# A change to a kernel

A Trainium2 kernel in raw Bass. Each change is traced through the code before it is run; then its result is given, and at the end why.

## The inputs

From the reference program:

~~~python
D_MODEL = 1024
BATCH = 1
SEQ = 512
DEPTH = 2
DEC_BATCH = 1
DEC_SEQ = 64
PAST_LEN = 128
CHUNK = 64
Q_BLOCK = 128
DSA_Q_BLOCK = 32
NORM_EPS = 1e-6
SUBLN_EPS = 1e-5
N_EVEN = (DEPTH + 1) // 2
N_ODD = DEPTH // 2
MLA_HEADS = 8
MLA_NOPE = 128
MLA_ROPE = 64
MLA_V = 128
Q_LORA = 384
KV_LORA = 256
ROPE_THETA = 10000.0
MLA_SCALE = (MLA_NOPE + MLA_ROPE) ** -0.5
DIFF_HEADS = 8
DIFF_DIM = 64
DIFF_SCALE = DIFF_DIM ** -0.5
DIFF_QK = DIFF_HEADS * 2 * DIFF_DIM
DSA_HEADS = 8
DSA_DIM = 128
DSA_W = DSA_HEADS * DSA_DIM
DSA_SCALE = DSA_DIM ** -0.5
IDX_HEADS = 8
IDX_DIM = 64
IDX_SCALE = IDX_DIM ** -0.5 * IDX_HEADS ** -0.5
DSA_TOPK = 256
NUM_BUCKETS = 32
MAX_DISTANCE = 128
REL_HEADS = 8
D_FF = -(-8 * D_MODEL // (3 * 256)) * 256
IN_EVEN = Q_LORA + KV_LORA + MLA_ROPE + 3 * DIFF_QK
SPLIT_EVEN = [Q_LORA, Q_LORA + KV_LORA, Q_LORA + KV_LORA + MLA_ROPE,
              Q_LORA + KV_LORA + MLA_ROPE + DIFF_QK, Q_LORA + KV_LORA + MLA_ROPE + 2 * DIFF_QK]
~~~

The reference program's inputs, by name, type and shape:

~~~text
x_prompt: float32 [1, 512, 1024]
x_sample: float32 [1, 64, 1024]
cache_mla_ckv: float32 [1, 1, 128, 256]
cache_mla_kpe: float32 [1, 1, 128, 64]
cache_diff_k: float32 [1, 1, 128, 8, 128]
cache_diff_v: float32 [1, 1, 128, 8, 128]
cache_dsa_k: float32 [1, 1, 128, 8, 128]
cache_dsa_v: float32 [1, 1, 128, 8, 128]
cache_dsa_kidx: float32 [1, 1, 128, 64]
g_attn_even: float32 [1, 1024]
w_in_even: float32 [1, 1024, 3776]
g_q_lora: float32 [1, 384]
w_q_up: float32 [1, 384, 1536]
g_kv_lora: float32 [1, 256]
w_kv_up: float32 [1, 256, 2048]
lambda_q1: float32 [1, 64]
lambda_k1: float32 [1, 64]
lambda_q2: float32 [1, 64]
lambda_k2: float32 [1, 64]
g_diff_subln: float32 [1, 128]
w_out_even: float32 [1, 2048, 1024]
g_attn_odd: float32 [1, 1024]
w_in_odd: float32 [1, 1024, 3656]
w_out_odd: float32 [1, 1024, 1024]
rel_bias_table: float32 [32, 8]
g_ffn: float32 [2, 1024]
w_gate: float32 [2, 1024, 2816]
w_up: float32 [2, 1024, 2816]
w_down: float32 [2, 2816, 1024]
g_final: float32 [1024]
~~~

## The kernel

This version passes the check below. Parts that the changes do not touch are left out, as marked.

~~~python
import math
from contextlib import ExitStack
import numpy as np
import concourse.bass as bass
from concourse import mybir
F32 = mybir.dt.float32
F32R = mybir.dt.float32r
BF16 = mybir.dt.bfloat16
ALU = mybir.AluOpType
ACT = mybir.ActivationFunctionType
P = 128
D = 1024
DT = D // P
SEQ, DEC, PAST = 512, 64, 128
CHUNK = 64
NT = SEQ + DEC
HALF = NT // 2
NK = NT + PAST
KHALF = NK // 2
QT = SEQ // P
TOK_TILES = QT + 1
NORM_EPS, SUBLN_EPS = 1e-6, 1e-5
HEADS = 8
HD = 128
Q_LORA, KV_LORA, ROPE = 384, 256, 64
QLT, KLT = Q_LORA // P, KV_LORA // P
MLA_SCALE = (HD + ROPE) ** -0.5
DIFF_DIM = 64
DIFF_SCALE = DIFF_DIM ** -0.5
DSA_SCALE = HD ** -0.5
IDX_DIM = 64
IDX_SCALE = IDX_DIM ** -0.5 * HEADS ** -0.5
LAM_INIT = 0.8 - 0.6 * math.exp(-0.3 * 0)
BUCKETS, MAX_DISTANCE = 32, 128
TOPK_PROMPT = min(256, SEQ // 4)
# ... lines 36 to 41 stand in the diff
EVEN_LAT = Q_LORA + KV_LORA + ROPE
ODD_IDX = 3 * HEADS * HD
UNIT = 8 * P
# ... lines 45 to 50 left out
BIAS_W = SEQ + DEC + PAST
# ... lines 52 to 56 left out
    def add(self, *name):
        self.index[name] = len(self.names)
        self.names.append(name)
    def at(self, *name):
        return self.index[name]
    def made(self, *name):
        return self.index[name] + 1
# ... lines 64 to 74 left out
def finished_pair(h):
    first = 0 if h < 16 else 16
# ... lines 77 to 97 left out
def out_tile(h, s):
    first = 0 if h < 16 else 16
# ... lines 100 to 135 left out
def build(nc, a, outs, scratch):
    units, acc, tr, sc, jobs = Order(), Order(), Order(), Order(), Order()
# ... lines 138 to 149 left out
    def group(*name, use=None):
        acc_pair[name] = use if use is not None else 1 - acc_pair.get(acc.names[-1] if acc.names else None, 1)
        acc.add(*name)
        acc_prev[name] = last_user.get(acc_pair[name])
        last_user[acc_pair[name]] = acc.made(*name)
    def scores(name, bank, last={}):
# ... lines 156 to 272 left out
    prods, copies, sums, mixes, seven_hi, seven_lo, hidden = (Order() for _ in range(7))
    def first_pair(part):
        return 0 if part else PLAIN
    def plan_pairs(layer, part):
        n, c0 = PARTS[part], first_pair(part)
        def add(order, what, c):
            order.add(what, layer, part, c)
# ... lines 280 to 291 left out
        for c in range(c0, n + 1):
# ... lines 293 to 337 left out
            if this:
                if c + 1 < n and (before or part):
                    add(seven_lo, "WG", c + 1)
                add(seven_lo, "S4", c)
                if c + 1 < n:
# ... lines 343 to 348 stand in the diff
            group("g", layer, m, use=0 if m else 3)
            unit("u", layer, m, end=("u", layer, m), splits_next=m == 0)
            group("u", layer, m, use=1)
        for part, n in enumerate(PARTS):
# ... lines 353 to 359 stand in the diff
            for m in range(DT):
                if m + AHEAD < DT or part == len(PARTS) - 1:
                    begins.append((("d", layer, part, m), units.at("d", layer, part, m), set(units.names)))
    for name in ("gain", "gv", "vrow"):
        group(name, use=1)
    KV_LATS, Q_LATS = (QLT, QLT + 1), (0, 1, 2)
    EARLY_LATS = 3
    LATS = KV_LATS + Q_LATS
    for i in KV_LATS:
        unit("lat", i, end=("lat", i))
        group("lat", i, use=KV_LATS.index(i))
    unit("kp", end=("kp",))
    SIDE = 0
    for i in Q_LATS:
        unit("lat", i, end=("lat", i))
        if i == 1:
            group("krow", use=SIDE)
# ... lines 377 to 403 left out
    for some in (EARLY_TILES, LATE_TILES):
        for i in range(HEADS // 2):
            for t in some:
                for m in range(2):
                    scores(("i", t, 2 * i + m), 2 * (t % 2 == 0) + m)
    for g in (16, 17):
        for w in "qkv":
            unit(w, g, end=(w, g))
            group(w, g)
# ... lines 413 to 415 left out
    tr.add("kc", 16)
    for h in LAYER_HEADS[1]:
# ... lines 418 to 428 stand in the diff
    unit_dmas[("kp",)] = 3
    for n in units.names:
# ... lines 431 to 436 left out
    def any_slot(n):
        if n[0] in ("q", "k", "v", "wo"):
            first = 6 if n[0] == "wo" else 8
            return first <= n[1] and (n[0] == "wo" or n[1] not in (16, 17))
        return n[0] in ("g", "u", "d")
    ffn_slots = [[], []]
    for n in units.names:
        if n[0] == "d" and n[3] == 0:
            for c in range(first_pair(n[2]), PARTS[n[2]]):
# ... lines 446 to 481 left out
    with ctx:
        base = (nc.sbuf_base + 63) // 64 * 64
        cursor = [base]
        def at(name, shape, dt, offset):
            return nc.alloc_sbuf_tensor_at(name, shape, dt, offset=offset)
# ... lines 487 to 499 left out
        X = sb("X", [P, DT, NT])
# ... lines 501 to 505 left out
        (raw, wh, wl), e = overlay(own, ("RAW3", [P, UNIT], F32), ("WH3", [P, UNIT], F32R), ("WL3", [P, UNIT], F32R))
# ... lines 507 to 509 left out
        RSTD = sb("RSTD", [P, NT])
        sq_off = cursor[0]
        SQ, SACC = sb("SQ", [P, NT]), sb("SACC", [P, NT])
        IDN, ONES = sb("IDN", [P, P]), sb("ONES", [P, P])
        IDB = sb("IDB", [P, P], BF16)
        NG = 5 * DT + QLT + KLT + 1
        GV = sb("GV", [P, NG])
# ... lines 517 to 519 left out
        STAT = sb("STAT", [P, 2, 8])
        RS = sb("RS", [P, 2, 8])
        SEED = sb("SEED", [P, 1])
# ... lines 523 to 532 left out
        second = cursor[0]
# ... lines 534 to 585 left out
        (G, SG, U, HF, TC), e = overlay(
            shared, ("G", [P, 2, NT], F32), ("SG", [P, 2, NT], F32), ("U", [P, 2, NT], F32), ("HF", [P, 2, NT], F32),
            ("TC", [P, 3, HALF], F32))
        (HH,), end6 = overlay(e, ("HH", [P, PARTS[0], 2, NT], F32R))
# ... lines 590 to 593 left out
        (YX,), e = overlay(end6, ("YX", [P, DT, NT], F32))
        assert e <= end7
        (YT, RT), e = overlay(shared, ("YT", [P, TOK_TILES, D], F32), ("RT", [P, TOK_TILES], F32))
# ... lines 597 to 602 left out
        S, T = [SS[:, 0:512], SS[:, 512:1024]], [TT[:, 0:512], TT[:, 512:1024]]
        BANKS = S + T
        PAIRS = ACC + [SS, TT]
        def sem(name):
            return ctx.enter_context(nc.semaphore(name))
        raw_in = [sem(f"raw_in{i}") for i in range(SLOTS_ALL)]
        w_hi, w_lo, w_lo_pool = sem("w_hi"), sem("w_lo"), sem("w_lo_pool")
        acc_done, acc_free = sem("acc_done"), sem("acc_free")
        t_done, t_free = sem("t_done"), sem("t_free")
        s_done, s_free = sem("s_done"), sem("s_free")
        job_hi, job_lo = sem("job_hi"), sem("job_lo")
        pe_hi, pe_lo = sem("pe_hi"), sem("pe_lo")
        x_in = [sem(f"x_in{i}") for i in range(XPARTS)]
        id_in, g_in, c_in, b_in, lam_in, rope_in, cc_in = (
            sem(n) for n in ("id_in", "g_in", "c_in", "b_in", "lam_in", "rope_in", "cc_in"))
        x_turned, x_taken, kp_done, kp_taken = (sem(n) for n in ("x_turned", "x_taken", "kp_done", "kp_taken"))
        qg_hi, v_st, v_ld = sem("qg_hi"), sem("v_st"), sem("v_ld")
        corners = sem("corners")
        bias_in, kc_in, kc_pool, vc_in = [sem(f"bias_in{i}") for i in range(2)], sem("kc_in"), sem("kc_pool"), sem("vc_in")
        kf_out, vf_out, lat_out, kif_out, y_out = (sem(n) for n in ("kf_out", "vf_out", "lat_out", "kif_out", "y_out"))
        keys_made = sem("keys_made")
        chain = sem("dve_chain")
        y_made = sem("y_made")
        Y_MADE = {"q": 1, "k": 2, "v": 3}
        tail_out, tail_hi, tail_lo = sem("tail_out"), sem("tail_hi"), sem("tail_lo")
        setup_c, setup_d = sem("setup_c"), sem("setup_d")
        xg_hi, xg_lo, sq_done, sacc = sem("xg_hi"), sem("xg_lo"), sem("sq_done"), sem("sacc")
        sum_done, sum_read, inv_done, rt_done, rows_done, rstd_done = (
            sem(n) for n in ("sum_done", "sum_read", "inv_done", "rt_done", "rows_done", "rstd_done"))
        lat_sq, sq_added, qg_lo = sem("lat_sq"), sem("sq_added"), sem("qg_lo")
        exp_done, sum_inverse, p_scaled, p_mixed = sem("exp_done"), sem("sum_inverse"), sem("p_scaled"), sem("p_mixed")
        pt_hi = sem("pt_hi")
        b_sq, rb_sqrt = sem("b_sq"), sem("rb_sqrt")
        sco_done, late_weighed, late_sco, sel_done = (sem(n) for n in ("sco_done", "late_weighed", "late_sco", "sel_done"))
        kidx_hi, kidx_lo = sem("kidx_hi"), sem("kidx_lo")
        prod_done, copy_done, sum_made, mix_made = (sem(n) for n in ("prod_done", "copy_done", "sum_made", "mix_made"))
        s7_hi, s7_lo, x_added = sem("s7_hi"), sem("s7_lo"), sem("x_added")
        xf_first, xf_second, xd_made, tb_hi, tb_lo = (
# ... lines 641 to 647 stand in the diff
        def pair(n):
            return PAIRS[acc_pair[acc.names[n]]]
        def raw_keys(g):
# ... lines 651 to 655 left out
        def halves(t):
            return t[:, :].rearrange("p (b c) -> p b c", b=2)[:, :, 0:HALF]
        def khalves(t):
            return t[:, :].rearrange("p (b c) -> p b c", b=2)[:, :, 0:KHALF]
        def two(t, n=HALF):
# ... lines 661 to 667 left out
        def rows_of(t):
            return P if t < QT else DEC
# ... lines 670 to 701 left out
        GOFF = {0: 0, 1: DT, 2: 2 * DT, 3: 3 * DT, 4: 4 * DT}
        GQ, GKV, GS = 5 * DT, 5 * DT + QLT, 5 * DT + QLT + KLT
        XFIN = DT
        block = ctx.enter_context(nc.Block())
        @block.sync
        def _(sp):
# ... lines 708 to 710 left out
            def unit_loads(name):
# ... lines 712 to 726 left out
                if w in ("q", "k", "v") and kind_of(g) != "mla":
                    src, first = (w_even, EVEN_LAT) if kind_of(g) == "diff" else (w_odd, 0)
# ... lines 729 to 742 left out
            def load_unit(*name):
# ... lines 744 to 751 left out
                if name[0] == "pe":
                    wq = a["w_q_up"][0]
                    half = ROPE // 2
                    for k in range(QLT):
                        rows = wq[k * P:(k + 1) * P, :].rearrange("p (h c) -> p h c", c=HD + ROPE)
# ... lines 757 to 956 left out
        def sum_bank(c):
            return ACC[0][:, 512 * (c % 2):512 * (c % 2) + HALF]
        def late_bank(c):
            return ACC[1][:, 512 * (c % 2):512 * (c % 2) + HALF]
        def blocks_of(layer, what):
            i, first = {"A11": (0, 0), "A12": (0, 1), "S1": (1, 0), "S2": (1, 1), "S3": (2, 0), "S4": (2, 1), "A22": (3, 0),
                        "WG": (0, 0), "S12": (1, 0)}[what]
            slot, n = ffn_slots[layer][i], 2 if what in ("WG", "S12") else 1
            c = slice(first * BLOCK, (first + n) * BLOCK)
            return WH[slot][:, c], WL[slot][:, c]
        def raw_blocks(layer, part, c):
            rg, ru = RAW[slot_of["G", layer, part, c]], RAW[slot_of["U", layer, part, c]]
            return rg[:, 0:BLOCK], rg[:, BLOCK:UNIT], ru[:, 0:BLOCK], ru[:, BLOCK:UNIT]
# ... lines 970 to 982 stand in the diff
        def _(pe):
            def open_pair(*name):
                if acc_prev[name]:
                    pe.wait_ge(acc_free, acc_prev[name])
                return pair(acc.at(*name))
            def unit_ready(*name):
                pe.wait_ge(*lo_made(name))
                return WH[slot_of[name]], WL[slot_of[name]]
            def k_tile(out, wh, wl, col, m, xh, xl, first, last, width=HALF):
                lh, ll = wh[:, col:col + m], wl[:, col:col + m]
                for part, (left, right) in enumerate(((lh, xh), (lh, xl), (ll, xh))):
                    for b in range(2):
                        ins = pe.matmul(out[0:m, 512 * b:512 * b + width], left, right[:, b * width:(b + 1) * width],
                                        start=(first and part == 0), stop=(last and part == 2))
                return ins
            def token_sums(out, source):
# ... lines 999 to 1007 left out
            def norm_sum(i):
# ... lines 1009 to 1015 left out
                pe.wait_ge(sacc, XFIN * i + XFIN)
                token_sums(S[0], SACC).then_inc(sum_done, 1)
# ... lines 1018 to 1020 left out
            def project_x(name, wname, k0, k1, norm, m=P, stride=P):
                out = open_pair(*name) if k0 == 0 else pair(acc.at(*name))
                wh, wl = unit_ready(*wname)
# ... lines 1024 to 1062 left out
            def latent_tile(i, m):
                wh, wl = unit_ready("lat", i)
# ... lines 1065 to 1067 left out
            first, second = KV_LATS
# ... lines 1069 to 1091 left out
            wh, wl = unit_ready("kp")
# ... lines 1093 to 1247 left out
            def first_half(p, m, low):
# ... lines 1249 to 1255 left out
                for left in (wh,) if low else (wh, wl):
                    for b in range(2):
                        right = (MIXl if low else MIXh)[:, 0, b * HALF:(b + 1) * HALF]
                        pe.matmul(out[:, 512 * b:512 * b + HALF], left[:, cols], right, start=(left is wh and not low), stop=False)
            def second_half(p, m, low, b):
                wh, wl = unit_ready("wo", p, m // 4)
                out, cols = pair(acc.at("wo", p, m)), slice(4 * P + (m % 4) * P, 4 * P + (m % 4 + 1) * P)
# ... lines 1263 to 1268 left out
                for left in (wh,) if low else (wh, wl):
                    right = (MIXl if low else MIXh)[:, 1, b * HALF:(b + 1) * HALF]
# ... lines 1271 to 1320 left out
            def seven_product(what, layer, part, c):
                left, right, out, first = {
# ... lines 1323 to 1329 left out
                for k in range(4):
                    if isinstance(right, int):
                        xh, xl = TB[:, right, 0, k, :], TB[:, right, 1, k, :]
                    else:
                        cols = slice(right[1] * HALF, (right[1] + 1) * HALF)
# ... lines 1335 to 1348 left out
            def cycle(layer, part, c):
                norm, c0 = 2 * layer + 1, first_pair(part)
                here = (layer, part, c)
                pe.wait_ge(s7_lo, seven_lo.made("WG", *here))
# ... lines 1353 to 1368 left out
                pe.wait_ge(s7_lo, seven_lo.made("S12", *here))
                pe.wait_ge(copy_done, copies.made("t1", *here))
                seven_product("P6", *here)
# ... lines 1372 to 1375 left out
                seven_product("P5", *here)
                pe.wait_ge(s7_lo, seven_lo.made("S3", *here))
                pe.wait_ge(copy_done, copies.made("t2", *here))
                seven_product("P7", *here)
            def down_tiles(layer, part, m, k0, k1):
                wh, wl = unit_ready("d", layer, part, m)
                out = pair(acc.at("d", layer, part, m))
                for k in range(k0, k1):
                    pe.wait_ge(h_lo, hidden.made(layer, part, k))
# ... lines 1385 to 1414 stand in the diff
            def down(layer, part):
                n = PARTS[part]
                last = (layer, part, n - 1)
                open_pair("d", layer, part, 0)
                pe.wait_ge(sum_made, sums.made("c11", *last))
                pe.wait_ge(s7_lo, seven_lo.made("S4", *last))
                down_tiles(layer, part, 0, 0, 2)
                sum_done_product(*last)
                last_product(*last)
                down_tiles(layer, part, 0, 2, n - 1)
                open_pair("d", layer, part, 1)
                pe.wait_ge(s7_lo, seven_lo.made("S12", *last))
                pe.wait_ge(mix_made, mixes.made("S4", *last))
                down_tiles(layer, part, 1, 0, n - 1)
# ... lines 1429 to 1446 stand in the diff
                def plain(w, m, k0, k1):
                    project_x((w, layer, m), (w, layer, m), k0, k1, norm)
                plain("g", 0, 0, 6)
# ... lines 1450 to 1457 left out
                for part, n in enumerate(PARTS):
# ... lines 1459 to 1500 left out
            def index_dots(t, i):
# ... lines 1502 to 1506 left out
                for c0, c1, k0 in spans:
                    kc = slice(k0, k0 + c1 - c0)
                    for part, (left, right) in enumerate(((QIh, KIh), (QIh, KIl), (QIl, KIh))):
                        for m in range(2):
                            rows = slice(IDX_DIM * m, IDX_DIM * (m + 1))
# ... lines 1512 to 1538 left out
            pe.transpose(out[:, 0:P], KIC[:, :], IDN[:, :]).then_inc(t_done, 1)
# ... lines 1540 to 1567 left out
            pe.wait_ge(s_free, sc.made("i", QT, HEADS - 1))
            cached_keys_turned(16)
            prepare(17, "k", 0, DT)
# ... lines 1571 to 1600 stand in the diff
        def _(act):
            def unit_hi(name):
                n = unit_cols[name]
# ... lines 1604 to 1608 left out
                act.activation(WH[slot][:, 0:n], RAW[slot][:, 0:n], ACT.Copy).then_inc(w_hi, 1)
# ... lines 1610 to 1612 left out
            def rotated_even_hi(g):
# ... lines 1614 to 1616 left out
                act.activation(QPE[0:ROPE, :], rotated(g)[0:ROPE, :], ACT.Copy).then_inc(pe_hi, 1)
            def rotated_odd_hi(g):
# ... lines 1619 to 1621 left out
                act.activation(QPO[ROPE:P, :], rotated(g)[ROPE:P, :], ACT.Copy).then_inc(pe_hi, 1)
            def job(*name):
# ... lines 1624 to 1632 left out
                act.activation(hi, src, ACT.Copy).then_inc(job_hi, 1)
            def x_tile(m, norm, gcol, x_made):
                act.wait_ge(*x_made)
                if norm < 4:
                    act.activation(XGh[:, m, :], X[:, m, :], ACT.Copy, scale=GV[:, gcol + m:gcol + m + 1]).then_inc(xg_hi, 1)
# ... lines 1638 to 1701 left out
            def exponents(h, t):
# ... lines 1703 to 1708 left out
                for m in range(maps(h)):
                    act.wait_ge(s_free, sc.made("s", h, t, m))
                    act.activation(PR[m][0:r, n % 2, 0:w], SX[m][0:r, 0:w], ACT.Exp, bias=STAT[0:r, n % 2, m:m + 1],
                                   scale=-1.0, accum_out=STAT[0:r, n % 2, 4 + m:5 + m]).then_inc(exp_done, 1)
# ... lines 1713 to 1813 left out
            def take_projection(what):
# ... lines 1815 to 1820 left out
                act.activation(two(dst), halves(pair(acc.at(what, 17))), ACT.Copy,
                               scale=DSA_SCALE / DIFF_SCALE if what == "q" else 1.0).then_inc(acc_free, 1)
# ... lines 1823 to 1927 left out
                    hidden_hi(layer, part, 1)
            def take_plain_up(layer, m):
# ... lines 1930 to 1942 stand in the diff
                for k in range(4, DT):
                    act.activation(XF[:, k, :], X[:, k, :], ACT.Copy,
                                   scale=GV[:, GOFF[norm - 1] + k:GOFF[norm - 1] + k + 1]).then_inc(xf_second, 1)
# ... lines 1946 to 1956 left out
                for part, n in enumerate(PARTS):
# ... lines 1958 to 1961 left out
                    last_part = part == len(PARTS) - 1
                    for m in range(DT):
                        if m >= 2 and ("d", layer, part, m) in splits:
                            begin("d", layer, part, m)
                        if m == 6 and not last_part:
                            seven_high("WG", layer, part + 1, 0)
# ... lines 1968 to 1975 stand in the diff
                                act.activation(XGh[:, m, :], X[:, m, :], ACT.Copy,
                                               scale=GV[:, GOFF[norm] + m:GOFF[norm] + m + 1]).then_inc(xg_hi, 1)
                            act.wait_ge(sacc, XFIN * norm + m)
                            act.activation(SQ[:, :], X[:, m, :], ACT.Square).then_inc(sq_done, 1)
# ... lines 1980 to 2001 left out
            def late_relus(i):
                for n in range(4 * i, 4 * i + 4):
# ... lines 2004 to 2014 left out
                    act.activation(PR[hh % 2][0:r, 0, 0:w], SX[hh % 2][0:r, 0:w], ACT.Copy,
                                   scale=WIDX[0:r, t, hh:hh + 1]).then_inc(late_weighed, 1)
# ... lines 2017 to 2019 left out
            act.activation(KIh[IDX_DIM:2 * IDX_DIM, 0:NT], YK[0:IDX_DIM, 0:NT], ACT.Copy).then_inc(kidx_hi, 1)
            job("qi", 0)
            act.wait_ge(t_done, tr.made("kic"))
            act.activation(KIh[:, NT:NK], T[tr.at("kic") % 2][:, 0:P], ACT.Copy).then_inc(pt_hi, 1)
# ... lines 2024 to 2046 left out
            act.dma_start(outs["dsa_kidx_sample"], KIF[0:DEC, QT, 0:IDX_DIM]).then_inc(kif_out, 16)
# ... lines 2048 to 2052 left out
            take_projection("k")
            take_projection("v")
            for h in LAYER_HEADS[1]:
# ... lines 2056 to 2070 stand in the diff
            def link(ins):
                steps[0] += 1
                ins.then_inc(chain, 1)
                dve.wait_ge(chain, steps[0])
# ... lines 2075 to 2086 left out
            def evacuate(name, write):
                dve.wait_ge(acc_done, acc.made(*name))
                write(pair(acc.at(*name))).then_inc(acc_free, 1)
# ... lines 2090 to 2093 left out
            def x_lo(m, norm):
                gcol = GOFF[norm] + m
                dve.wait_ge(xg_hi, XFIN * norm + m + 1)
                dve.scalar_tensor_tensor(out=XGl[:, m, :], in0=X[:, m, :], scalar=GV[:, gcol:gcol + 1],
                                         in1=XGh[:, m, :].bitcast(F32), op0=ALU.mult, op1=ALU.subtract).then_inc(xg_lo, 1)
            def inverse_means(sums, column, width, eps, read, inverted):
# ... lines 2100 to 2104 left out
                dve.reciprocal(means, means).then_inc(inverted, 1)
# ... lines 2106 to 2127 left out
            dve.tensor_copy(GV[:, 0:DT], pair(acc.at("gain"))[:, 0:DT]).then_inc(acc_free, 1)
# ... lines 2129 to 2189 left out
            def query_rstd():
                rows = pair(acc.at("qrow"))[:, 0:NT]
# ... lines 2192 to 2465 left out
            def mix(what, layer, part, c):
                here, c0 = (layer, part, c), first_pair(part)
# ... lines 2468 to 2503 left out
            def add_up(what, layer, part, c):
                here, q, n = (layer, part, c), c % 2, hidden.made(layer, part, c)
# ... lines 2506 to 2525 left out
            def token_sum(layer, i):
                first, second = slice(0, HALF), slice(HALF, NT)
# ... lines 2528 to 2546 left out
            def cycle(layer, part, c):
# ... lines 2548 to 2570 left out
                if this:
# ... lines 2572 to 2575 left out
                    if not before and not part:
                        token_sum_lo(layer, 3, 1)
                    seven_low("S4", layer, part, c)
# ... lines 2579 to 2599 stand in the diff
                link(dve.tensor_tensor(SQB[:, 0:2, :], SQB[:, 0:2, :], SQB[:, 2:4, :], ALU.add))
                dve.tensor_tensor(SACC[:, :], SQB[:, 0, :], SQB[:, 1, :], ALU.add).then_inc(sacc, XFIN)
            def ffn(layer):
# ... lines 2603 to 2605 left out
                for k in range(4):
                    dve.tensor_scalar(XF[:, k, :], X[:, k, :], GV[:, GOFF[norm - 1] + k:GOFF[norm - 1] + k + 1], None,
# ... lines 2608 to 2614 left out
                evacuate(("g", layer, 0), times(G[:, 0, :], RSTD))
# ... lines 2616 to 2628 left out
                for part, n in enumerate(PARTS):
# ... lines 2630 to 2633 left out
                    last_part = part == len(PARTS) - 1
                    for m in range(DT):
# ... lines 2636 to 2641 left out
                        if m == 7 and not last_part:
                            seven_low("S12", layer, part + 1, 0)
                        tmp = G[:, m % 2, :]
# ... lines 2645 to 2654 stand in the diff
                        dve.tensor_tensor(X[:, m, :], tmp, X[:, m, :], ALU.add).then_inc(x_added, 1)
                        if last_part and norm < 4 and m:
                            x_lo(m - 1, norm)
                        if last_part and norm == 4:
                            dve.wait_ge(x_added, down_made(layer, part, m))
                            dve.tensor_scalar(YX[:, m, :], X[:, m, :], GV[:, GOFF[4] + m:GOFF[4] + m + 1], None,
                                              ALU.mult).then_inc(y_done, 1)
# ... lines 2662 to 2738 left out
            for t in EARLY_TILES:
                dve.wait_ge(sco_done, scored.made(t, HEADS - 1))
                link(dve.memset(score_of(t)[0:CHUNK, keys_of(t) - CHUNK:], BIG))
# ... lines 2742 to 2752 left out
            for h in LAYER_HEADS[1]:
                attention(h)
            tail(23, 3)
# ... lines 2756 to 2780 stand in the diff
                for name in splits[place]:
                    if by_pool(name):
# ... lines 2783 to 2788 left out
                pool.wait_ge(job_hi, jobs.made(*name))
                pool.tensor_tensor(lo, src, hi.bitcast(F32), ALU.subtract).then_inc(job_lo, 1)
# ... lines 2791 to 2797 stand in the diff
                        pool.wait_ge(sacc, n)
                        pool.tensor_tensor(SACC[:, :], SACC[:, :], squares_of(norm, m), ALU.add).then_inc(sacc, 1)
            pool.memset(ONES[:, :], 1.0).then_inc(setup_c, 1)
# ... lines 2801 to 2809 left out
            for i, lam in enumerate(("lambda_q1", "lambda_k1", "lambda_q2", "lambda_k2")):
                pool.dma_start(LV[:, i, :], bass.AP(a[lam].tensor, 0, [[0, P], [1, DIFF_DIM]])).then_inc(lam_in, 16)
            add_squares(0)
            first, second = KV_LATS
            pool.wait_ge(lat_sq, KLT)
            pool.tensor_tensor(SQL[:, first, :], SQL[:, first, :], SQL[:, second, :], ALU.add).then_inc(sq_added, 1)
# ... lines 2816 to 2822 left out
            def load_bias(h):
# ... lines 2824 to 2828 left out
                for row, rows, c0, n, at_0 in ((0, P, 0, SEQ - CHUNK, P - 1), (CHUNK, CHUNK, SEQ - CHUNK, CHUNK, SEQ - 1 + CHUNK),
# ... lines 2830 to 2832 left out
                    pool.dma_start(MH[h % 2][row:row + rows, c0:c0 + n], src).then_inc(bias_in[h % 2], 16)
# ... lines 2834 to 2904 left out
            def ffn(layer):
                for part, n in enumerate(PARTS):
                    for m in range(n):
                        here, q, made = (layer, part, m), m % 2, hidden.made(layer, part, m)
# ... lines 2909 to 3023 left out
    rows = {"prompt": SEQ, "sample": DEC}
    for group, n in rows.items():
        for name, cols, _ in [("y", D, None)] + _TOKEN_OUTS:
# ... lines 3027 to 3033 left out
    for group, n in rows.items():
# ... lines 3035 to 3037 left out
~~~

## The check

Each version is built for the chip and then run in the instruction-level simulator with its race detector on. The run must end, and the outputs must be finite and agree with the reference within bounds. A version can fail by a data race, a semaphore race, a deadlock, NaN or inf, wrong values, a read of memory that it has not written, or a refusal by the build. The simulator fills memory that was never written with NaN and refuses most reads of bytes that still belong to an earlier tile.

## Change 1, to the kernel above

~~~diff
--- before.py
+++ after.py
@@ -36,6 +36,7 @@
 TOPK_SAMPLE = min(256, (PAST + DEC) // 4)
 D_FF = 2816
 FT = D_FF // P
+EARLY_ROWS = 2 * P
 PARTS = (8, 8, 6)
 PLAIN = 2
 BLOCK = 4 * P
@@ -343,6 +344,9 @@
                     add(mixes, "S1", c + 1)
                     add(mixes, "S2", c + 1)
     DOWN_PAIRS = (2, 3, 0, 1, 0, 1, 0, 1)
+    LAST_ROWS = range(4, DT)
+    def in_stretches(layer, part, m):
+        return layer == 1 and part == len(PARTS) - 1 and m in LAST_ROWS
     def plan_ffn(layer):
         for m in range(PLAIN):
             unit("g", layer, m, end=("g", layer, m), splits_next=m == 0)
@@ -353,7 +357,8 @@
             plan_pairs(layer, part)
             for m in range(DT):
                 unit("d", layer, part, m, cols=n * P, end=("d", layer, part, m), splits_next=False)
-                group("d", layer, part, m, use=DOWN_PAIRS[m])
+                if not in_stretches(layer, part, m):
+                    group("d", layer, part, m, use=DOWN_PAIRS[m])
                 used = set(units.names[:-1])
                 if m < AHEAD:
                     begins.append((("ahead", layer, part, m), units.at("d", layer, part, m) - AHEAD, used))
@@ -418,11 +423,18 @@
         plan_attention(h)
     plan_tail(23)
     plan_ffn(1)
-    group("sum", 4, use=0)
+    for m in LAST_ROWS:
+        group("early", m, use=0 if m < 6 else 1)
+    for m in LAST_ROWS:
+        group("d", 1, len(PARTS) - 1, m, use=0 if m < 6 else 1)
+        if m == LAST_ROWS[0]:
+            group("sum", 3, use=1)
+    group("sum", 4, use=1)
     group("sum", 5, use=1)
-    for c in range(2):
-        for t in range(QT):
-            tr.add("y", t, c)
+    for some in (range(2), range(2, QT)):
+        for c in range(2):
+            for t in some:
+                tr.add("y", t, c)
     for c in range(2):
         tr.add("y", QT, c)
     unit_dmas = {n: 1 for n in units.names}
@@ -641,7 +653,7 @@
             sem(n) for n in ("xf_first", "xf_second", "xd_made", "tb_hi", "tb_lo"))
         sg_done, h_out, h_hi, h_lo = (sem(n) for n in ("sg_done", "h_out", "h_hi", "h_lo"))
         y_done, y_root, y_rstd = sem("y_done"), sem("y_root"), sem("y_rstd")
-        last_first, x_first, sq_first = sem("last_first"), sem("x_first"), sem("sq_first")
+        x_first, sq_first, sacc_first, y_first = sem("x_first"), sem("sq_first"), sem("sacc_first"), sem("y_first")
         y_taken = [sem(f"y_taken{c}") for c in range(2)]
         lam_dot, lam_exp, lat_ready, lat_inverse, lat_root, rb_recip = (
             sem(n) for n in ("lam_dot", "lam_exp", "lat_ready", "lat_inverse", "lat_root", "rb_recip"))
@@ -970,13 +982,15 @@
         def mixed(what):
             return {"S1": T[0], "S2": T[1], "S3": S[1], "S4": S[1], "S12": TT}[what]
         TB_MADE = {0: 1, 1: 2, 2: 3, 3: 4}
-        RESULT_PAIRS = (3, 2, 0, 1, 3)
+        RESULT_PAIRS = (3, 2, 3, 2, 0)
         def result_bank(t, c):
             return PAIRS[RESULT_PAIRS[t]][:, 512 * c:512 * (c + 1)]
         def result_sums(n):
-            return pair(acc.at("sum", n))[:, 512:512 + TOK_TILES]
-        def ends_all(layer, part, m):
-            return layer == 1 and part == len(PARTS) - 1 and m == DT - 1
+            first = {3: 512, 4: 0, 5: 8}[n]
+            return pair(acc.at("sum", n))[:, first:first + TOK_TILES]
+        def stretch_bank(m):
+            return pair(acc.at("d", 1, len(PARTS) - 1, m))[:, 512 * (m % 2):512 * (m % 2 + 1)]
+        EARLY, LATE = slice(0, EARLY_ROWS), slice(EARLY_ROWS, NT)
         def down_made(layer, part, m):
             return DT * (len(PARTS) * layer + part) + m + 1
         @block.tensor
@@ -1385,30 +1399,50 @@
                     ins = k_tile(out, wh, wl, k * P, P, HH[:, k, 0, :], HH[:, k, 1, :], k == 0, k == PARTS[part] - 1)
                 if k1 == PARTS[part]:
                     ins.then_inc(acc_done, 1)
-            def last_down_tile(layer, part, m):
-                wh, wl = unit_ready("d", layer, part, m)
-                out, n = pair(acc.at("d", layer, part, m)), PARTS[part]
-                for b, (signal) in enumerate((last_first, acc_done)):
-                    cols = slice(b * HALF, (b + 1) * HALF)
-                    for k in range(n):
-                        pe.wait_ge(h_lo, hidden.made(layer, part, k))
-                        w = slice(k * P, (k + 1) * P)
-                        products = ((wh, HH[:, k, 0, cols]), (wh, HH[:, k, 1, cols]), (wl, HH[:, k, 0, cols]))
-                        for i, (left, right) in enumerate(products):
-                            ins = pe.matmul(out[:, 512 * b:512 * b + HALF], left[:, w], right,
-                                            start=(k == 0 and i == 0), stop=(k == n - 1 and i == 2))
-                    ins.then_inc(signal, 1)
+            def stretch(m, rows):
+                wh, wl = unit_ready("d", 1, len(PARTS) - 1, m)
+                n = PARTS[-1]
+                for k in range(n):
+                    w = slice(k * P, (k + 1) * P)
+                    products = ((wh, HH[:, k, 0, rows]), (wh, HH[:, k, 1, rows]), (wl, HH[:, k, 0, rows]))
+                    for i, (left, right) in enumerate(products):
+                        ins = pe.matmul(stretch_bank(m)[:, 0:rows.stop - rows.start], left[:, w], right,
+                                        start=(k == 0 and i == 0), stop=(k == n - 1 and i == 2))
+                ins.then_inc(acc_done, 1)
+            def down_in_stretches():
+                here = (1, len(PARTS) - 1)
+                for m in LAST_ROWS:
+                    pe.wait_ge(acc_free, acc.made("d", *here, 2 if m < 6 else 3))
+                    stretch(m, EARLY)
+                    turn_result(0, m - 2)
+                    turn_result(1, m - 2)
+                for m in LAST_ROWS:
+                    pe.wait_ge(acc_free, acc.made(*(("sum", 3) if m == DT - 1 else ("early", m))))
+                    stretch(m, LATE)
+                    if m == LAST_ROWS[0]:
+                        for i in (DT - 2, DT - 1):
+                            turn_result(0, i)
+                            turn_result(1, i)
+                        pe.wait_ge(acc_free, acc.made("early", DT - 1))
+                        pe.wait_ge(sacc_first, len(LAST_ROWS))
+                        result_square_sums(3, SACC, 0, 2).then_inc(acc_done, 1)
+            def result_square_sums(n, source, t0, t1):
+                for t in range(t0, t1):
+                    r = rows_of(t)
+                    ins = pe.matmul(result_sums(n)[0:r, t:t + 1], source[:, t * P:t * P + r], ONES[:, 0:1], start=True, stop=True)
+                return ins
             def turn_result(t, m):
                 r, c = rows_of(t), m // 4
                 if m == 0 and t < 2:
                     pe.wait_ge(acc_free, acc.made("d", 1, len(PARTS) - 1, 1 - t))
-                if m == 0 and t in (2, 3):
-                    pe.wait_ge(acc_free, acc.made("d", 1, len(PARTS) - 1, DT - 4 + t))
-                if m == 4 and t in (2, 3):
-                    pe.wait_ge(acc_free, acc.made("sum", 2 + t))
+                if m % 4 == 0 and t in (2, 3):
+                    pe.wait_ge(y_taken[c], t - 1)
                 if m % 4 == 0 and t == QT:
-                    pe.wait_ge(y_taken[c], 1)
-                pe.wait_ge(y_done, m + 1)
+                    pe.wait_ge(acc_free, acc.made("d", 1, len(PARTS) - 1, LAST_ROWS[c]))
+                if t < 2 and m in LAST_ROWS:
+                    pe.wait_ge(y_first, m - LAST_ROWS[0] + 1)
+                else:
+                    pe.wait_ge(y_done, m + 1)
                 ins = pe.transpose(result_bank(t, c)[0:r, (m % 4) * P:(m % 4 + 1) * P], YX[:, m, t * P:t * P + r], IDN[:, :])
                 if m % 4 == 3:
                     ins.then_inc(t_done, 1)
@@ -1429,18 +1463,19 @@
                 down_tiles(layer, part, 0, n - 1, n)
                 down_tiles(layer, part, 1, n - 1, n)
                 for m in range(2, DT):
+                    if in_stretches(layer, part, m):
+                        continue
                     open_pair("d", layer, part, m)
                     if m == 2:
                         pe.wait_ge(copy_done, copies.made("u1", *last))
                     if m == 3:
                         pe.wait_ge(sum_made, sums.made("c12", *last))
-                    if ends_all(layer, part, m):
-                        last_down_tile(layer, part, m)
-                    else:
-                        down_tiles(layer, part, m, 0, n)
+                    down_tiles(layer, part, m, 0, n)
                     if layer == 1 and part == len(PARTS) - 1:
                         turn_result(0, m - 2)
                         turn_result(1, m - 2)
+                if layer == 1 and part == len(PARTS) - 1:
+                    down_in_stretches()
             def ffn(layer):
                 norm = 2 * layer + 1
                 pe.wait_ge(t_free, tr.made("p", 15 if layer == 0 else 23, QT))
@@ -1571,30 +1606,19 @@
             prepare(17, "v", 0, DT)
             run_layer_attention(1)
             ffn(1)
-            def result_square_sums(n, source, t0, t1):
-                for t in range(t0, t1):
-                    r = rows_of(t)
-                    ins = pe.matmul(result_sums(n)[0:r, t:t + 1], source[:, t * P:t * P + r], ONES[:, 0:1], start=True, stop=True)
-                return ins
-            open_pair("sum", 4)
+            for t in (2, 3):
+                for m in range(4):
+                    turn_result(t, m)
             pe.wait_ge(sacc, XFIN * 5 - 1)
-            result_square_sums(4, SACC, 0, TOK_TILES).then_inc(acc_done, 1)
-            for t in range(2):
-                turn_result(t, DT - 2)
-            for m in range(4):
-                turn_result(2, m)
-            open_pair("sum", 5)
-            pe.wait_ge(sq_first, 1)
-            result_square_sums(5, SQ, 0, 2)
-            for m in range(4):
-                turn_result(3, m)
+            pe.wait_ge(acc_free, acc.made("d", 1, len(PARTS) - 1, DT - 2))
+            result_square_sums(4, SACC, 2, TOK_TILES).then_inc(acc_done, 1)
+            for t in (2, 3):
+                for m in range(4, DT - 1):
+                    turn_result(t, m)
             pe.wait_ge(sq_done, XFIN * 5)
             result_square_sums(5, SQ, 2, TOK_TILES).then_inc(acc_done, 1)
-            for t in range(2):
+            for t in (2, 3):
                 turn_result(t, DT - 1)
-            for t in (2, 3):
-                for m in range(4, DT):
-                    turn_result(t, m)
             for m in range(DT):
                 turn_result(QT, m)
         @block.scalar
@@ -1930,13 +1954,31 @@
                 act.wait_ge(acc_done, acc.made("u", layer, m))
                 act.wait_ge(acc_free, acc.made("g", layer, m))
                 act.activation(two(U[:, m, :]), halves(pair(acc.at("u", layer, m))), ACT.Copy).then_inc(acc_free, 1)
-            def last_squares(layer, part, m):
-                act.activation(SEED[:, :], ONES[:, 0:1], ACT.Sqrt)
+            def early_square(m):
+                if m == DT - 2:
+                    act.activation(SEED[:, :], ONES[:, 0:1], ACT.Sqrt)
+                i = m - LAST_ROWS[0]
+                if i:
+                    act.wait_ge(sacc_first, i)
+                else:
+                    act.wait_ge(sacc, XFIN * 4 + m)
+                act.wait_ge(x_first, i + 1)
+                act.activation(SQ[:, EARLY], X[:, m, EARLY], ACT.Square).then_inc(sq_first, 1)
+            def late_square(m):
                 act.wait_ge(sacc, XFIN * 4 + m)
-                act.wait_ge(x_first, 1)
-                act.activation(SQ[:, 0:HALF], X[:, m, 0:HALF], ACT.Square).then_inc(sq_first, 1)
-                act.wait_ge(x_added, down_made(layer, part, m))
-                act.activation(SQ[:, HALF:NT], X[:, m, HALF:NT], ACT.Square).then_inc(sq_done, 1)
+                act.wait_ge(x_added, down_made(1, len(PARTS) - 1, m))
+                act.activation(SQ[:, LATE], X[:, m, LATE], ACT.Square).then_inc(sq_done, 1)
+            def early_result():
+                act.wait_ge(acc_free, acc.made("sum", 3))
+                act.activation(RT[:, 0:2], RT[:, 0:2], ACT.Sqrt).then_inc(y_root, 1)
+                act.wait_ge(y_rstd, 1)
+                for t in range(2):
+                    take_result(t)
+            def take_result(t):
+                r = rows_of(t)
+                act.wait_ge(t_done, tr.made("y", t, 1))
+                act.activation(YT[0:r, t, D // 2:D], result_bank(t, 1)[0:r, :], ACT.Copy,
+                               scale=RT[0:r, t:t + 1]).then_inc(y_taken[1], 1)
             def ffn(layer):
                 norm = 2 * layer + 2
                 begin("g", layer, 0)
@@ -1968,8 +2010,8 @@
                         if m == 7 and not last_part:
                             seven_high("S12", layer, part + 1, 0)
                         if last_part:
-                            if ends_all(layer, part, m):
-                                last_squares(layer, part, m)
+                            if in_stretches(layer, part, m):
+                                early_square(m)
                                 continue
                             act.wait_ge(x_added, down_made(layer, part, m))
                             if norm < 4:
@@ -2056,15 +2098,16 @@
                 attention(h)
             tail(23, 3)
             ffn(1)
+            late_square(LAST_ROWS[0])
+            early_result()
+            for m in LAST_ROWS[1:]:
+                late_square(m)
             act.wait_ge(acc_free, acc.made("sum", 5))
-            act.activation(RT[:, 0:QT], RT[:, 0:QT], ACT.Sqrt)
+            act.activation(RT[:, 2:QT], RT[:, 2:QT], ACT.Sqrt)
             act.activation(RT[0:DEC, QT:TOK_TILES], RT[0:DEC, QT:TOK_TILES], ACT.Sqrt).then_inc(y_root, 1)
-            act.wait_ge(y_rstd, 1)
-            for t in range(TOK_TILES):
-                r = rows_of(t)
-                act.wait_ge(t_done, tr.made("y", t, 1))
-                act.activation(YT[0:r, t, D // 2:D], result_bank(t, 1)[0:r, :], ACT.Copy,
-                               scale=RT[0:r, t:t + 1]).then_inc(y_taken[1], 1)
+            act.wait_ge(y_rstd, 2)
+            for t in range(2, TOK_TILES):
+                take_result(t)
         @block.vector
         def _(dve):
             steps = [0]
@@ -2579,21 +2622,29 @@
                     if c + 1 < n:
                         mix("S1", layer, part, c + 1)
                         mix("S2", layer, part, c + 1)
-            def last_rows(layer, part, m, tmp):
-                out = pair(acc.at("d", layer, part, m))
-                gain = GV[:, GOFF[4] + m:GOFF[4] + m + 1]
-                first, second = slice(0, HALF), slice(HALF, NT)
-                dve.wait_ge(last_first, 1)
-                link(dve.tensor_tensor(tmp[:, first], out[:, first], RSTD[:, first], ALU.mult))
-                dve.tensor_tensor(X[:, m, first], tmp[:, first], X[:, m, first], ALU.add).then_inc(x_first, 1)
-                dve.wait_ge(x_first, 1)
-                dve.tensor_scalar(YX[:, m, first], X[:, m, first], gain, None, ALU.mult)
-                dve.wait_ge(acc_done, acc.made("d", layer, part, m))
-                dve.tensor_tensor(tmp[:, second], out[:, 512:512 + HALF], RSTD[:, second], ALU.mult).then_inc(acc_free, 1)
-                dve.wait_ge(acc_free, acc.made("d", layer, part, m))
-                dve.tensor_tensor(X[:, m, second], tmp[:, second], X[:, m, second], ALU.add).then_inc(x_added, 1)
-                dve.wait_ge(x_added, down_made(layer, part, m))
-                dve.tensor_scalar(YX[:, m, second], X[:, m, second], gain, None, ALU.mult).then_inc(y_done, 1)
+            def early_rows(m):
+                made = m - LAST_ROWS[0] + 1
+                tmp = HF[:, m % 2, EARLY]
+                dve.wait_ge(acc_done, acc.made("early", m))
+                if made > 2:
+                    dve.wait_ge(x_first, made - 2)
+                dve.tensor_tensor(tmp, stretch_bank(m)[:, 0:EARLY_ROWS], RSTD[:, EARLY], ALU.mult).then_inc(acc_free, 1)
+                dve.wait_ge(acc_free, acc.made("early", m))
+                dve.tensor_tensor(X[:, m, EARLY], tmp, X[:, m, EARLY], ALU.add).then_inc(x_first, 1)
+                dve.wait_ge(x_first, made)
+                dve.tensor_scalar(YX[:, m, EARLY], X[:, m, EARLY], GV[:, GOFF[4] + m:GOFF[4] + m + 1], None,
+                                  ALU.mult).then_inc(y_first, 1)
+            def late_rows(m):
+                made = down_made(1, len(PARTS) - 1, m)
+                tmp = HF[:, m % 2, LATE]
+                dve.wait_ge(acc_done, acc.made("d", 1, len(PARTS) - 1, m))
+                dve.wait_ge(x_added, made - 2)
+                dve.tensor_tensor(tmp, stretch_bank(m)[:, 0:NT - EARLY_ROWS], RSTD[:, LATE], ALU.mult).then_inc(acc_free, 1)
+                dve.wait_ge(acc_free, acc.made("d", 1, len(PARTS) - 1, m))
+                dve.tensor_tensor(X[:, m, LATE], tmp, X[:, m, LATE], ALU.add).then_inc(x_added, 1)
+                dve.wait_ge(x_added, made)
+                dve.tensor_scalar(YX[:, m, LATE], X[:, m, LATE], GV[:, GOFF[4] + m:GOFF[4] + m + 1], None,
+                                  ALU.mult).then_inc(y_done, 1)
             def add_squares(norm):
                 dve.wait_ge(sq_done, XFIN * norm + DT)
                 link(dve.tensor_tensor(SQB[:, 0:4, :], SQB[:, 0:4, :], SQB[:, 4:8, :], ALU.add))
@@ -2645,10 +2696,10 @@
                         if m == 0:
                             dve.wait_ge(sg_done, hidden.made(layer, part, n - 1))
                             dve.wait_ge(acc_free, acc.made("u", layer, 1))
-                        if m >= 2:
+                        if m >= 2 and not in_stretches(layer, part, m):
                             dve.wait_ge(x_added, down_made(layer, part, m - 2))
-                        if ends_all(layer, part, m):
-                            last_rows(layer, part, m, tmp)
+                        if in_stretches(layer, part, m):
+                            early_rows(m)
                             continue
                         evacuate(("d", layer, part, m), times(tmp, RSTD))
                         dve.wait_ge(acc_free, acc.made("d", layer, part, m))
@@ -2756,25 +2807,36 @@
             ffn(1)
             def result_means(n):
                 dve.wait_ge(acc_done, acc.made("sum", n))
-                for r, cols in ((P, slice(0, QT)), (DEC, slice(QT, TOK_TILES))):
+                for r, cols in ((P, slice(0, 2)),) if n == 3 else ((P, slice(2, QT)), (DEC, slice(QT, TOK_TILES))):
                     sums, means = result_sums(n)[0:r, cols], RT[0:r, cols]
-                    if n == 4:
+                    if n < 5:
                         ins = dve.tensor_scalar(means, sums, 1.0 / D, NORM_EPS, ALU.mult, ALU.add)
                     else:
                         ins = dve.scalar_tensor_tensor(out=means, in0=sums, scalar=1.0 / D, in1=means, op0=ALU.mult, op1=ALU.add)
                 ins.then_inc(acc_free, 1)
-            result_means(4)
-            dve.wait_ge(acc_free, acc.made("sum", 4))
-            result_means(5)
-            dve.wait_ge(y_root, 1)
-            dve.reciprocal(RT[:, 0:QT], RT[:, 0:QT])
-            dve.reciprocal(RT[0:DEC, QT:TOK_TILES], RT[0:DEC, QT:TOK_TILES]).then_inc(y_rstd, 1)
-            dve.wait_ge(y_rstd, 1)
-            for t in range(TOK_TILES):
+            def take_result(t):
                 r = rows_of(t)
                 dve.wait_ge(t_done, tr.made("y", t, 0))
                 dve.tensor_scalar(YT[0:r, t, 0:D // 2], result_bank(t, 0)[0:r, :], RT[0:r, t:t + 1], None,
                                   ALU.mult).then_inc(y_taken[0], 1)
+            late_rows(LAST_ROWS[0])
+            result_means(3)
+            dve.wait_ge(y_root, 1)
+            dve.reciprocal(RT[:, 0:2], RT[:, 0:2]).then_inc(y_rstd, 1)
+            dve.wait_ge(y_rstd, 1)
+            for t in range(2):
+                take_result(t)
+            for m in LAST_ROWS[1:]:
+                late_rows(m)
+            result_means(4)
+            dve.wait_ge(acc_free, acc.made("sum", 4))
+            result_means(5)
+            dve.wait_ge(y_root, 2)
+            dve.reciprocal(RT[:, 2:QT], RT[:, 2:QT])
+            dve.reciprocal(RT[0:DEC, QT:TOK_TILES], RT[0:DEC, QT:TOK_TILES]).then_inc(y_rstd, 1)
+            dve.wait_ge(y_rstd, 2)
+            for t in range(2, TOK_TILES):
+                take_result(t)
         @block.gpsimd
         def _(pool):
             def begin(*place):
@@ -2791,7 +2853,18 @@
             def add_squares(norm):
                 for m in range(DT if norm < 4 else DT - 1):
                     n = XFIN * norm + m
+                    if norm == 4 and m == LAST_ROWS[0]:
+                        pool.wait_ge(sacc, n)
+                        for i in range(len(LAST_ROWS)):
+                            if i:
+                                pool.wait_ge(sacc_first, i)
+                            pool.wait_ge(sq_first, i + 1)
+                            pool.tensor_tensor(SACC[:, EARLY], SACC[:, EARLY], SQ[:, EARLY], ALU.add).then_inc(sacc_first, 1)
                     pool.wait_ge(sq_done, n + 1)
+                    if norm == 4 and m in LAST_ROWS:
+                        pool.wait_ge(sacc, n)
+                        pool.tensor_tensor(SACC[:, LATE], SACC[:, LATE], SQ[:, LATE], ALU.add).then_inc(sacc, 1)
+                        continue
                     if m == 0:
                         pool.tensor_copy(SACC[:, :], squares_of(norm, m)).then_inc(sacc, 1)
                     else:
~~~

### Trace

1. The diff, hunk by hunk.
 - `EARLY_ROWS = 256`. `LAST_ROWS` is m=4..7 of the last part of layer 1.
 - Planning adds `early` groups for 4..7 (pairs 0,0,1,1), d4..d7 (0,0,1,1), `sum` 3 after d4 (pair 1), and `sum` 4 and 5 (both pair 1). The `y` order of `tr` changes.
 - Semaphores: `last_first` goes; `sacc_first` and `y_first` come.
 - `RESULT_PAIRS` becomes (3,2,3,2,0). `result_sums` starts at 512, 0, 8. `stretch_bank` gives one bank per m.
 - PE gets `stretch`, `down_in_stretches`, new waits in `turn_result`, and a new tail.
 - Act splits its squares and results in two. DVE gets `early_rows` and `late_rows` with tmp in HF. Pool adds squares in two column ranges.

2. Counter order of `acc`. The plan gives d0..d3, early4..7, d4, sum3, d5, d6, d7, sum4, sum5. PE increments `acc_done` in that order: four EARLY stretches, LATE m=4, `result_square_sums(3…)`, LATE 5..7, sum 4, sum 5. DVE frees in the same order: `early_rows` 4..7, `late_rows(4)`, `result_means(3)`, `late_rows` 5..7, means 4 and 5. Each tile has one increment on each counter.

3. Stretch banks. d4 is ACC0 bank 0, d5 ACC0 bank 1, d6 ACC1 bank 0, d7 ACC1 bank 1. EARLY writes 256 columns, LATE 320, so each fits one bank. EARLY m=4,5 wait for d2's free (pair 0), m=6,7 for d3's (pair 1). LATE m=4..6 wait for `("early", m)`. LATE m=7 waits for `("sum", 3)`, which lies at column 512 of ACC1, the same bank. sum3 itself waits for early7. Every reuse of a stretch bank by EARLY, LATE and sum3 is covered.

4. Does LATE read weights that are gone? Units d4..d7 must stay resident together. `ffn_slots[layer][i]` uses index 3 and RAW3/WH3/WL3 exist, so there are at least four slots; their assignment is in left-out lines. No unit follows d7, and `end=("d", …)` now names the LATE group, so a slot is not released at EARLY. HH readiness: `down_tiles` on PE already waited `h_lo` for all k at m=0..3, ahead on the same queue.

5. Result banks. t=0 uses TT, t=1 SS, after d1 and d0 are free. t=2 (TT) waits `y_taken[c] >= 1`, t=3 (SS) `>= 2`; these are the takes of t=0 and t=1, half by half. t=4 uses ACC0: c=0 waits d4's free, c=1 d5's, matching banks 0 and 1. `t_done` order by PE: (0,0),(1,0),(0,1),(1,1),(2,0),(3,0),(2,1),(3,1),(4,0),(4,1). The new `tr` order is the same.

6. Squares, with XFIN=8. After m=3 `sacc` is 36 and `sq_done` is 36. Act's early m=4 waits `sacc` 36 and `x_first` 1; Pool waits 36 and `sq_first` 1, then gives `sacc_first` 1. Trip m=5 waits `sacc_first` 1 and `x_first` 2; m=7 ends at `sacc_first` 4. PE's sum3 waits for 4 and reads SACC columns 0:256. Late: `sq_done` 37, `sacc` 37, up to `sacc` 39 after m=6; late m=7 makes `sq_done` 40 without an add. sum4 waits 39, sum5 waits 40. EARLY and LATE column ranges are disjoint, so Pool's LATE adds do not touch what sum3 reads.

7. Can the chain stall? PE's `turn_result(…, 6)` needs `y_first` 3, which needs only EARLY stretches already issued. `result_means(3)` follows `late_rows(4)`, whose tile PE finishes before sum3. Act reaches `early_result` after `late_square(4)`, which needs x_added of d4 from `late_rows(4)`. DVE then waits `y_root` 1, which needs acc_free of sum3, already given. PE's LATE m=7 needs that same free. No cycle appears.

8. HF as tmp and the overlay. Sizes per partition: G 0–4608, SG to 9216, U to 13824, HF to 18432, TC to 21888. YT[t] starts at 4096·t and RT lies at 20480–20500. The early results write YT[0] and YT[1], bytes 0–8192, over G and SG only; HF stays free for `late_rows`. G's last reads are the m=2,3 adds; Act's x_added waits for those tiles precede its `y_root`, and DVE waits on that. YT[3] and YT[4] overlap HF, but are written after `y_rstd` 2, past `late_rows(7)` and its x_added wait. HF's hidden contents are finished, as `h_lo` precedes the down products.

9. sum4 and sum5. `first = {3: 512, 4: 0, 5: 8}[n]` and both groups have `use=1`: sum4 fills ACC1 columns 2..4, sum5 columns 10..12. Both are in ACC1 bank 0, partitions 0–127 (0–63 for t=4). DVE reads sum4 in `result_means(4)` and frees it. Does PE wait for that free before writing sum5? The removed tail had `open_pair("sum", 5)`, and it put sum4 in pair 0 and sum5 in pair 1. The new tail has, between the two, `turn_result(t, m)` for t=2,3 and m=4..6, then `pe.wait_ge(sq_done, XFIN * 5)`.

10. Follow those waits. `turn_result` waits `y_taken[1] >= 1` and 2 (Act, after the early half) and `y_done` up to 7 (`late_rows(6)`). `sq_done` 40 comes from `late_square(7)`, which waits `sacc` 39 and x_added of d7. That x_added comes from the add in `late_rows(7)`. On DVE the YX scaling and then `result_means(4)` come after that add. Nothing PE waits on lies at or after `result_means(4)`; the first wait on acc_free of sum4 is DVE's own.

11. So the read of sum4 and the write of sum5 are unordered. From x_added of d7, DVE has one 320-column scaling before reading bank 0; Act has one 320-column square before PE writes bank 0. These spans are similar, so overlap is plausible. Bytes are disjoint, but the Trainium skill's PSUM page says two engines on one bank and quadrant collide even at disjoint columns, and that guarding must be by bank × quadrant. DVE only waits for `acc_done` of sum4, which does not hold PE back.

12. Other neighbours: sum4's write to bank 0 waits for d6's free, and DVE's read of d7 is in bank 1. sum5's own read waits `acc_done` of sum5. The reciprocals wait `y_root` 2, and Act's second Sqrt waits acc_free of sum5. Those are ordered.

13. Weighing: counters, values and progress close in the printed lines. One fault remains: PE's sum5 matmuls against DVE's `result_means(4)` read in ACC1 bank 0, with no wait between. The bytes differ, so detection depends on bank-level checking; the values would otherwise be right. The forecast is a race by PSUM bank conflict.

Verdict before the run: it fails with a data race (chance of passing: 32 in 100).

### Result

The version failed with a data race.

~~~text
PsumBankConflict: PSUM bank conflict (core 0): PE WRITE(ACC1) and the earlier DVE READ(ACC1) both use PSUM bank 2, partitions 0-31, and nothing orders them: the earlier instruction is DVE instruction #1985 and engine PE is only synchronized with DVE instructions through #1982.
Prior Instruction I-23777 : DVE TensorScalarPtr out=[dt.float32@RT_151_set+4:[[5, 64], [1, 1]]] in=[dt.float32@ACC1_set+4:[[1024, 64], [1, 1]], 0.0009765625, 0.000001] op0=AluOpType.mult reverse0=False op1=AluOpType.add reverse1=False apply_transpose=False is_tensor_scalar_addr=False is_scalar_tensor_tensor=False is_tensor_tensor_scan=False negate_second_output=False  update:S[acc_free]++1
Current Instruction I-15705 :  PE Matmult wait:S[sq_done]>=40 out=[dt.float32@ACC1_set+10:[[1024, 128], [1, 1]]] in=[dt.float32@ONES_68_set:[[128, 128], [1, 1]], dt.float32@SQ_65_set+256:[[576, 128], [1, 128]]] start_tensor_calc=True stop_tensor_calc=True tile_size=(128, 128) tile_position=(0, 0) 
~~~

## Trying a fix

Steps 9 to 11 found this: PSUM bank 2 is bank 0 of ACC1. DVE #1985 reads sum 4 from `ACC1_set+4`; PE writes sum 5 at +10 after `sq_done` 40, synchronized only through #1982. A wait for sum 4's free supplies the order and leaves the layout alone.

~~~diff
--- before.py
+++ after.py
@@ -1617,4 +1617,5 @@
                     turn_result(t, m)
             pe.wait_ge(sq_done, XFIN * 5)
+            pe.wait_ge(acc_free, acc.made("sum", 4))
             result_square_sums(5, SQ, 2, TOK_TILES).then_inc(acc_done, 1)
             for t in (2, 3):
~~~

`result_means(4)` puts its `acc_free` increment on its last read of the bank, so PE writes sum 5 after both reads. DVE reaches that increment with sum 4 and the d7 tile already issued by PE, so no cycle arises. The next `acc_free` increment needs sum 5's `acc_done`, which follows the wait. The risk left is a later fault in the final results or their output DMAs, hidden until now; the printed counts there close. Chance of passing: 87 in 100.

The patched version passed the check.

The run confirms that the added wait closes the conflict and that no later fault was hidden behind it in the simulator; the patched version was not run on a chip. The patch cures the fault. It gives up the overlap of sum 5's matmuls with the reads in `result_means(4)`, while the early and late stretches stay. The offset of sum 5 in `result_sums` is another place to mend: a start at column 512 would put it in the other bank of its pair, whose last read, of d7, the wait for `sq_done` 40 already covers.

## Why change 1 failed

The rule is that PSUM is guarded by bank × quadrant, not by address. A run on a chip can go wrong too: by the Trainium skill's PSUM page, a TensorE write that overlaps a VectorE read of one bank and quadrant raises `PSUM_COLLISION`, and the read may return wrong data. Before the change, `use=0` for sum 4 and `use=1` for sum 5 put them in different pairs. Neither version was run on a chip.

The trace in hindsight. The forecast was right. Steps 9 to 11 decided it and hold: the two sums share a bank, and every wait of PE before sum 5 ends at or before the d7 add. The message settles step 13's doubt whether bank-level overlap is checked. That values "would otherwise be right", the slot assignment of step 4 (left-out lines) and the HF overlay of step 8 were open; the patched version differs from the failing one only in one wait and passes, so the simulator settles them, not the chip. Step 11's "similar" spans were an estimate, not needed for an ordering fault.

To carry over. When a change moves two accumulator groups into the same PSUM bank and quadrant at different columns, find the waits, direct or through other engines, that put the second group's write after the first group's reads; disjoint columns do not replace it, since the PSUM page guards by bank × quadrant.
